# A change to a kernel

A Trainium2 kernel in raw Bass. Each change is traced through the code before it is run; then its result is given, and at the end why.

## The inputs

From the reference program:

~~~python
D_MODEL = 1024
BATCH = 1
SEQ = 256
DEPTH = 2
HEAD_DIM = 64
N_RET = 6
N_NSA = 6
N_KV = 2
HPG = N_NSA // N_KV
N_GM = 4
GM_DIM = 64
RET_W = N_RET * HEAD_DIM
NSA_W = N_NSA * HEAD_DIM
GM_W = N_GM * GM_DIM
MIX_W = RET_W + NSA_W + GM_W
RET_CHUNK = 128
CMP_LEN = 32
CMP_STRIDE = 16
SEL_BLOCK = 64
N_SEL = 16
WINDOW = 512
Q_BLOCK = 128
GM_CHUNK = 128
N_BUCKETS = 32
MAX_DISTANCE = 128
ROPE_THETA = 10000.0
D_FF = -(-8 * D_MODEL // (3 * 256)) * 256
SPLIT_SIZES = (RET_W, RET_W, RET_W, RET_W, NSA_W, 3 * 2 * N_KV * HEAD_DIM, 3 * N_NSA, 2 * GM_W)
IN_W = sum(SPLIT_SIZES)
EPS = 1e-6
BIG = 1e9
NEG = -1e30
DEPTH_2 = 1
D_MIX = D_MODEL
GLA_WIDTH = D_MIX // 2
S5_WIDTH = D_MIX - GLA_WIDTH
GLA_HEADS = 4
GLA_DV = GLA_WIDTH // GLA_HEADS
GLA_DK = GLA_DV // 2
GLA_LOWRANK = 16
GLA_TAU = 16.0
GLA_CHUNK = 64
S5_CH = 16
S5_GROUPS = S5_WIDTH // S5_CH
S5_STATE = 64
DT_MIN = 1e-3
DT_MAX = 1e-1
N_EXPERTS = 32
TOP_K = 4
D_FF_2 = D_MODEL
SWIGLU_ALPHA = 1.702
SWIGLU_LIMIT = 7.0
def setup_inputs(seed=0):
    out = dict(first_inputs(seed))
    for name, value in second_inputs(seed + 1).items():
        if name != "x":
            out[name + "_2"] = value
    return out
def setup_inputs(seed=0):
    import zlib
    import numpy as np
    out = dict(_drawn_inputs(seed))
    spreads = {}
    factors = {'nsa_q_gain': 8.0,
     'nsa_k_gain': 8.0,
     'gm_b': 3.543,
     'mix_post_g_2': 3.163,
     'ffn_post_g_2': 4.708,
     'b_alpha_2': 2.954,
     'gla_norm_g_2': 3.2,
     's5_lambda_re_2': 200.0,
     's5_lambda_im_2': 2.74,
     's5_log_dt_2': 2.872,
     's5_b_re_2': 13.504,
     's5_b_im_2': 10.036,
     's5_c_re_2': 3.508,
     's5_c_im_2': 3.536,
     's5_glu_b_2': 8.0,
     'router_b_2': 4.303,
     'exp_b_gu_2': 8.0,
     'exp_b_down_2': 8.0}
    for name, (base, spread) in spreads.items():
        noise = np.random.default_rng([zlib.crc32(name.encode()), seed]).standard_normal(out[name].shape)
        drawn = base * np.exp(spread * noise) if base else spread * noise
        out[name] = __import__('jax').numpy.asarray(drawn.astype(out[name].dtype))
    for name, factor in factors.items():
        out[name] = (out[name] * factor).astype(out[name].dtype)
    return out
~~~

## The kernel

This version passes the check below. Parts that the changes do not touch are left out, as marked.

~~~python
from contextlib import ExitStack
import numpy as np
import concourse.bass as bass
from concourse import mybir
F32 = mybir.dt.float32
I32 = mybir.dt.int32
U32 = mybir.dt.uint32
ALU = mybir.AluOpType
ACT = mybir.ActivationFunctionType
AX_X = mybir.AxisListType.X
P = 128
T, TT = 256, 2
D, KC = 1024, 8
DEPTH = 2
# ... lines 15 to 17 left out
HD, NH = 64, 6
# ... lines 19 to 21 left out
IN_W = W_GM + 512
# ... lines 23 to 26 left out
WIDTH = [sum(w for _, _, w in piece) for piece in PIECES]
# ... lines 28 to 30 left out
FF = 2816
FF_BLOCKS, FF_TILES = FF // 256, FF // 128
# ... lines 33 to 36 left out
K_ID, K_GAIN, K_FLIP, K_COS, K_SIN, K_DEC, K_TRI = 0, 128, 136, 264, 328, 392, 392 + 6 * 256
K_CM = K_TRI + 128
K_SUT, K_ONE, K_IOTA, K_E32, K_RST, K_SEL, K_GM = (K_CM + 32 + i for i in (0, 128, 256, 384, 416, 672, 800))
# ... lines 40 to 42 left out
K_ALL = K_EM + 128
# ... lines 44 to 103 left out
    def to(self, ins, sem, value):
        ins.then_inc(sem, 1)
        self.eng.wait_ge(sem, value)
# ... lines 107 to 112 left out
def stream_plan():
    layer = [("win", n) for n in range(5)] + [("cw1", 0)] + [("win", n) for n in range(5, WIN_BLOCKS)] + [("wout", n) for n in range(2)]
    for i in range(FF_BLOCKS):
        layer.append(("gu", i))
        if i % 2 == 1 or i == FF_BLOCKS - 1:
# ... lines 118 to 123 stand in the diff
def last_plan():
    keys = [("gu", 0), ("gu", 1), ("dn", 0), ("params", 0), ("ada", 0), ("ada", 1), ("gu", 2)]
    for i in range(1, MODS):
        keys.append(("gu", i + 2))
        if i % 2 == 0:
            keys.append(("dn", i // 2))
# ... lines 130 to 134 left out
LAST_SLOT = {("dn", 5): 4, ("win2", 0): 2, ("win2", 2): 1, ("win2", 1): 0, ("win2", 3): 0, ("wout2", 1): 1, ("wout2", 0): 0}
def place_loads():
    place, done = {}, [0] * RING
    for n, (key, l) in enumerate(LOADS):
# ... lines 139 to 141 left out
        if n < len(LAYER_LOADS):
            slot = n % LAYER_RING
        elif key in LAST_SLOT:
            slot = LAST_SLOT[key]
        elif kind == "gu":
            slot = 1 + i % 2
        else:
            slot = 0 if kind == "dn" else 4 + i % 2
# ... lines 150 to 152 left out
PLACE, LOADS_BEFORE = place_loads()
USES_BEFORE = [n + (s >= 2) for s, n in enumerate(LOADS_BEFORE)]
SUMS_BEFORE = USES_BEFORE[3] + 2
def counts_before(steps):
    at, out = 0, {}
    for name, n in steps:
# ... lines 159 to 164 stand in the diff
    ("sg_t", 1), ("o_sq", 2), ("ot_e", 1), ("gl_s", 4), ("w_s1_0", 2), ("w_s2_0", 2), ("w_s1_1", 2), ("w_h0", 1), ("w_lc", 1), ("w_l0", 1), ("w_s2_1", 2), ("w_h1", 1), ("w_l1", 1),
    ("m_exp", 1), ("m_gc", 1)])
DVE2 = counts_before([("u_ang", 1), ("u_cs", 1), ("u_cm", 1), ("x_add_0", 1), ("n_y_0", 1), ("x_add_1", 1), ("n_xn_1", 1),
    ("n_hd_1", 4), ("u_ed", 1), ("al_d", 1), ("al_b", 1), ("al_q", 1), ("sc_d", 2), ("st_d", 1), ("go_d", 2), ("s5_d", 1), ("w_x2_0", 2), ("w_x2_1", 2), ("w_h1", 1),
    ("m_ch", 1), ("m_top", 1), ("m_gd", 1), ("m_cnt", 1), ("m_tab", 1), ("r_done", 2)])
def program(nc, a, out, scratch):
    ctx = ExitStack()
    with ctx:
# ... lines 173 to 176 left out
        mega = sb("mega", [P, 4096 * RING + TT * D + TT * IN_W])
        ring = mega[:, 0:4096 * RING].rearrange("p (s n) -> p s n", s=RING)
        x = sb("x", [P, TT, D])
        xn = mega[:, 4096 * RING:4096 * RING + TT * D].rearrange("p (t d) -> p t d", t=TT)
        hT = sb("hT", [P, KC, T])
# ... lines 182 to 186 left out
        tenth = sb("tenth", [P, 4096])
        par = sb("par", [P, PC_N])
        bm = sb("bm", [P, NH, T])
        K = sb("K", [P, K_ALL])
        tmp = sb("tmp", [P, 1536])
        st = sb("st", [P, 256])
        sti = sb("sti", [P, 32], I32)
        hid = sb("hid", [64, 4, 60])
        kc = sb("kc", [32, 4, P])
# ... lines 196 to 198 left out
        PS = ctx.enter_context(nc.psum_tensor("PS", [P, 8, 512], F32))
        mix = xn
        hTf = hT[:, :, :].rearrange("p k t -> p (k t)")
        ws = ring[:, 4:6, :].rearrange("p s n -> p (s n)")
        mixT = ws[:, 0:2048].rearrange("p (k t) -> p k t", k=KC)
        S = [ws[:, 2048 + 384 * i:2432 + 384 * i] for i in range(4)]
# ... lines 205 to 209 left out
        hrep = ws[0:64, 7392:7482].rearrange("p (g r n) -> p g r n", g=2, r=3)
# ... lines 211 to 214 left out
        ident = K[:, K_ID:K_ID + P]
        tTf = late[:, 0:13 * T]
        act_T = [tTf[:, 512 * i:512 * i + 512] for i in range(2)]
        th_T = tTf[:, 1024:1536]
        gs_T = [tTf[:, 1536 + 512 * i:2048 + 512 * i] for i in range(2)]
# ... lines 220 to 225 stand in the diff
        g_row = pf[:, 2048:4096]
        p2 = pf[:, 4096:4096 + Q_N]
        g_ffn = K[:, K_DEC:K_DEC + 1024]
        junk = K[:, K_DEC + 1024:K_DEC + 1536]
# ... lines 230 to 274 left out
        def slot_of(r, s):
            at = (6 * r + s) % SLOTS
            if at >= 8:
                return late[:, 0:4096] if at == 8 else tenth[:]
            return mega[:, 4096 * at:4096 * at + 4096]
# ... lines 280 to 291 stand in the diff
        freed = [sem(f"freed{i}") for i in range(RING)]
        block = ctx.enter_context(nc.Block())
        def source(key, l):
# ... lines 295 to 309 left out
        def _(sp):
            sp.dma_start(x[:, 0, :], a["x"][0, 0:P, :]).then_inc(g.s_id, 16)
            for n, (key, l) in enumerate(LOADS):
                if key[0] == "params":
# ... lines 314 to 316 left out
                    sp.dma_start(g_row, a["ada_b_gates"].broadcast_to([P, 2048])).then_inc(g.r_row, 16)
                    sp.dma_start(post, a["post_gains"].broadcast_to([P, 2048])).then_inc(g.r_row, 16)
# ... lines 319 to 323 left out
                slot, use = PLACE[key, l]
                sp.wait_ge(freed[slot], use + 1)
                src, width = source_2(key) if key[0] in ("ada", "win2", "wout2") else source(key, l)
                if n == 0:
                    sp.dma_start(ring[:, slot, 0:width // 2], src[:, 0:width // 2]).then_inc(g.r_ssm, 16)
                    sp.dma_start(x[:, 1, :], a["x"][0, P:2 * P, :]).then_inc(g.s_x, 16)
                    sp.dma_start(ring[:, slot, width // 2:width], src[:, width // 2:width]).then_inc(landed[slot], 16)
                    continue
                if n == LAYER_RING - 1:
                    sp.wait_ge(g.s_b0, 1)
                    sp.dma_start(scratch, brow).then_inc(g.s_b1, 16)
                    sp.dma_start(K[:, K_FLIP:K_ALL], a["constants"][:, K_FLIP:K_ALL]).then_inc(g.s_k, 16)
                    sp.wait_ge(g.s_b1, 16)
                    rows = bass.AP(scratch.tensor, 0, [[1, P], [512, NH], [1, T]])
                    sp.dma_start(bias_in.rearrange("p (h t) -> p h t", h=NH), rows).then_inc(g.s_b2, 16)
# ... lines 339 to 370 left out
        def _(act):
# ... lines 372 to 382 left out
            for l in range(DEPTH):
                def turned(done, n, t, gain):
                    for c in range(4, 8):
                        ins = nc.scalar.activation(hT[:, c, P * t:P * t + P], PS[:, 5 + 2 * t, P * (c - 4):P * (c - 4) + P], ACT.Copy,
                                                   scale=gain[:, c:c + 1])
# ... lines 388 to 408 left out
                def keys_turned(br, bank):
                    for gr in range(2):
                        for h2 in range(2):
                            rows = slice(64 * gr, 64 * gr + 64)
                            ins = nc.scalar.activation(tT[64 * h2:64 * h2 + 64, 9 + 2 * br + gr, :], PS[rows, bank, 0:256], ACT.Copy,
                                                       scale=par[rows, PC_KG + 1 + br:PC_KG + 2 + br])
# ... lines 415 to 418 left out
                def exps(p):
                    for i in range(2):
                        c = 2 * p + i
                        act.wait_ge(g.s_sd, l * 12 + c + 1)
# ... lines 423 to 427 left out
                def probs(c):
                    act.wait_ge(g.s_tp, l * 12 + c + 1)
                    if c >= 2:
                        act.wait_ge(g.s_pv, l * 12 + c - 1)
# ... lines 432 to 434 left out
                act.wait_ge(g.s_pd, l * 7 + 2)
                link.to(nc.scalar.activation(st[:, 0:36].rearrange("p (t c) -> p t c", t=TT), proj[:, :, NG:NG + 18], ACT.Tanh, scale=0.5),
                        g.s_gt, l + 1)
                act.wait_ge(g.s_tq, l + 1)
                keys_turned(0, 3)
                act.wait_ge(g.s_tk, l + 1)
# ... lines 441 to 457 left out
                probs(8)
                probs(9)
# ... lines 460 to 466 stand in the diff
                act.wait_ge(g.s_g1, l + 1)
                link.to(nc.scalar.activation(tmp[:, 0:1024], tmp[:, 0:1024], ACT.Tanh, scale=GELU_A), g.s_g2, l + 1)
                act.wait_ge(g.s_c10, l + 1)
                link.to(nc.scalar.activation(pcm[:], pcm[:], ACT.Exp), g.s_c11, l + 1)
# ... lines 471 to 476 left out
                act.wait_ge(g.s_pd, l * 7 + 7)
# ... lines 478 to 482 left out
                for t in range(TT):
                    act.wait_ge(g.s_mr, TT * l + t + 1)
                    link.to(nc.scalar.activation(mixT[:, 0:3, P * t:P * t + P], PS[:, 7 - t, 0:384].rearrange("p (k t) -> p k t", k=3), ACT.Copy),
                            g.s_mre, TT * l + t + 1)
                for t in range(TT):
                    act.wait_ge(g.s_xt2, TT * l + t + 1)
                    turned(g.s_ha2, TT * l, t, par[:, PC_FFN:PC_FFN + 8])
                act.wait_ge(g.s_hd2, TT * l + 2)
# ... lines 491 to 502 stand in the diff
                    if l == DEPTH - 1 and i == 0:
                        act.wait_ge(g.r_par, 16)
                        link.to(nc.scalar.activation(cs, p2[:, Q_C:Q_C + 8], ACT.Tanh, scale=0.5), g.act2, ACT2["c_th"] + 1)
# ... lines 506 to 515 left out
                act.wait_ge(g.s_dn, l * FF_BLOCKS + FF_BLOCKS)
                act.sem_inc(freed[PLACE[("dn", FF_BLOCKS // 2), l][0]], 1)
# ... lines 518 to 602 left out
            for q in range(4):
                link.to(nc.scalar.activation(yw[:, 256 * q:256 * q + 256], PS[:, q // 2, 256 * (q % 2):256 * (q % 2) + 256], ACT.Tanh,
                                             scale=0.25, bias=s5v[:, GLB][:, q:q + 1]), g.act2, ACT2["gl_s"] + q + 1)
# ... lines 606 to 663 left out
        def _(v):
# ... lines 665 to 690 left out
            def modulated(m):
                for i in range(2):
                    n = 2 * m + i
                    slot, use = PLACE[("ada", n), 1]
# ... lines 695 to 697 left out
                    wt = ring[:, slot, :].rearrange("p (k n) -> p k n", k=KC)
# ... lines 699 to 785 left out
            for l in range(DEPTH):
                def turned(done, n, t, gain):
# ... lines 788 to 806 left out
                def weighted(p):
                    for i in range(2):
                        c = 2 * p + i
                        br, h = c // NH, c % NH
                        v.wait_ge(g.s_ex, l * 12 + c + 1)
# ... lines 812 to 816 left out
                if l == 0:
                    v.wait_ge(g.s_xt, 1)
                    turned(g.s_hd, 0, 0, K[:, K_GAIN:K_GAIN + 8])
                    row_squares(0)
                    v.wait_ge(g.s_x, 16)
                    row_squares(1)
                    v.wait_ge(g.s_xt, 2)
                    turned(g.s_hd, 0, 1, K[:, K_GAIN:K_GAIN + 8])
                    v.wait_ge(g.s_b3, 1)
                    v.wait_ge(g.s_oh, 32)
                    link.to(v.tensor_tensor(brow, PS[0:NH, 2, :], oh[0:NH, 512:1024], ALU.add), g.s_b0, 1)
                else:
                    v.wait_ge(g.s_par, 16 * l + 16)
                    for t in range(TT):
                        v.wait_ge(g.s_xt, TT * l + t + 1)
# ... lines 832 to 834 left out
                v.sem_inc(g.s_y, 1)
                projected(0)
                v.wait_ge(g.s_pa, l * 7 + 1)
# ... lines 838 to 845 left out
                v.wait_ge(g.s_pa, l * 7 + 2)
# ... lines 847 to 850 left out
                link.to(v.tensor_tensor(tb[:, :, 10, :].rearrange("p t (c d) -> p t c d", d=HD), kw.rearrange("p t (h d) -> p t h d", d=HD),
                                        y, ALU.mult), g.s_n2, l + 1)
                if l == 0:
                    v.wait_ge(g.s_par, 16)
                    v.wait_ge(g.s_k, 16)
                v.wait_ge(g.s_tq, l + 1)
                qg = par[:, PC_QG:PC_QG + 1]
# ... lines 858 to 867 stand in the diff
                biased(1)
                weighted(1)
                biased(2)
# ... lines 871 to 876 left out
                v.wait_ge(g.s_t0, l + 1)
                for gr in range(2):
                    for h2 in range(2):
                        rows, half = slice(64 * gr, 64 * gr + 64), slice(64 * h2, 64 * h2 + 64)
                        src = PS[rows, 5, :].rearrange("p (j c) -> p j c", j=2)[:, :, 16 * h2:16 * h2 + 240].rearrange("p j (i m) -> p j i m", m=16)
                        pe = par[half, PC_PE:PC_PE + 32].rearrange("p (j m) -> p j m", j=2).unsqueeze(2).broadcast_to([64, 2, NCMP, 16])
                        ins = v.tensor_tensor(blocks[half, :, gr, :].rearrange("p j (i m) -> p j i m", m=16), src, pe, ALU.add)
                        if gr + h2 == 2:
                            link.to(ins, g.s_e3, l + 1)
                        else:
                            link(ins)
# ... lines 888 to 904 stand in the diff
                link(v.scalar_tensor_tensor(u, z, GELU_B, z, ALU.mult, ALU.mult))
# ... lines 906 to 912 stand in the diff
                link(v.tensor_tensor(kc[0:30, 1, 0:64], kc[0:30, 0, 0:64], kc[0:30, 0, 0:64], ALU.mult))
# ... lines 914 to 920 stand in the diff
                    link(v.tensor_tensor(RS[h][:, 0:256], PS[:, 2 + h % 2, 0:256], dec, ALU.mult))
# ... lines 922 to 928 stand in the diff
                                                 par[:, PC_KG:PC_KG + 1], K[:, K_BDK + 3 * gr:K_BDK + 3 * gr + 3].unsqueeze(2).broadcast_to([P, 3, NCMP]),
                                                 ALU.mult, ALU.mult)
                    if gr == 0:
                        link(ins)
                    else:
                        link.to(ins, g.s_c8, l + 1)
# ... lines 935 to 942 left out
                v.wait_ge(g.s_c9, l + 1)
# ... lines 944 to 951 left out
                v.wait_ge(g.s_c11, l + 1)
# ... lines 953 to 985 left out
                for t in range(TT):
                    v.wait_ge(g.s_wo, TT * l + t + 1)
                    if t == 1:
                        v.sem_inc(freed[PLACE[("wout", 1), l][0]], 1)
                        if l == DEPTH - 1:
                            v.sem_inc(freed[4], 1)
                            v.sem_inc(freed[5], 1)
# ... lines 993 to 1004 left out
                rsqrt(mean_eps(2, D), 2, dst=y_ff)
                for t in range(TT):
                    ins = v.tensor_scalar(diag[:, t, :], ident, y_ff[:, t:t + 1], None, ALU.mult)
                    if t == 0:
                        link(ins)
                    else:
# ... lines 1011 to 1026 stand in the diff
                        beside(i)
                if l == DEPTH - 1:
                    break
                for t in range(TT):
                    if t == 0:
                        v.wait_ge(g.s_df, l + 1)
                    else:
                        v.wait_ge(g.s_dn, l * FF_BLOCKS + FF_BLOCKS)
# ... lines 1035 to 1053 left out
            v.wait_ge(g.s_dn, DEPTH * FF_BLOCKS)
# ... lines 1055 to 1061 left out
            def rotated(q):
# ... lines 1063 to 1067 left out
                if q == 0:
                    v.wait_ge(freed[4], LOADS_BEFORE[4] + 1)
# ... lines 1070 to 1234 left out
            def modulated(ch, value):
                v.wait_ge(g.m_xt, value)
                to = xg.rearrange("p (c h n) -> p c h n", c=4, h=2)
                scale, bias = (m.rearrange("p (h c) -> p c h", h=2).unsqueeze(3).broadcast_to([P, 4, 2, 64]) for m in (gain_f, shift_f))
# ... lines 1239 to 1306 left out
        def _(pe):
            def arrived(key, l):
                slot, use = PLACE[key, l]
                pe.wait_ge(landed[slot], 16 * use + 16)
                return ring[:, slot, :]
# ... lines 1312 to 1321 left out
            def summed(m):
                for i in range(2):
                    pe.wait_ge(g.d_acc, 2 * m + i + 1)
                    bank = 4 + 2 * ((m + 1) % 2) + i
# ... lines 1326 to 1339 left out
            for l in range(DEPTH):
# ... lines 1341 to 1347 left out
                def first_rows():
                    w0 = ring[:, PLACE[("win", 0), 0][0], 0:KC * WIDTH[0]].rearrange("p (k n) -> p k n", k=KC)
                    def part(t, ks):
# ... lines 1351 to 1366 left out
                def projection():
                    for b in range(1 if l == 0 else 0, WIN_BLOCKS):
                        wt = arrived(("win", b), l)[:, 0:KC * WIDTH[b]].rearrange("p (k n) -> p k n", k=KC)
# ... lines 1370 to 1386 left out
                def turn_queries():
                    pe.wait_ge(g.s_n1, l + 1)
                    for c in range(4):
                        for t in range(TT):
                            bank, o = ((4, 0), (4, 256), (5, 0), (3, 0))[c]
# ... lines 1392 to 1398 left out
                def scores(p):
# ... lines 1400 to 1402 left out
                    else:
                        pe.wait_ge(g.s_sd, l * 12 + 2 * p)
# ... lines 1405 to 1412 left out
                    for i in range(2):
                        pe.matmul(PS[:, 2 + i, 256:384], qs[i][:, 0:128], ks[i][:, 0:128], start=True, stop=True).then_inc(g.s_sc, 1)
                def turn(c):
                    pe.wait_ge(g.s_sw, l * 12 + c + 1)
                    if c >= 1:
                        pe.wait_ge(g.s_pt, l * 12 + c)
                    for b, o in ((2, 0), (0, 128), (1, 256)):
                        ins = pe.transpose(PS[:, 4, o:o + P], S[c % 4][:, P * b:P * b + P], ident)
                    ins.then_inc(g.s_tp, 1)
                def values(p):
                    pe.wait_ge(g.s_pt, l * 12 + 2 * p + 2)
# ... lines 1424 to 1429 left out
                    first = p // 3 == 0 and p % 3 in (0, 2)
                    for i, (rows, bank, o) in enumerate(at):
                        pe.matmul(PS[rows, bank, o:o + 256], vs[i][0], PT[i][:, 0:256], start=first, stop=False, skip_group_check=True)
                    for i, (rows, bank, o) in enumerate(at):
                        pe.matmul(PS[rows, bank, o + 128:o + 256], vs[i][1], PT[i][:, 256:384], start=False, stop=False,
                                  skip_group_check=True).then_inc(g.s_pv, 1)
                def turn_compressed():
                    pe.wait_ge(g.s_pd, l * 7 + 4)
                    pe.wait_ge(g.s_pa, l * 7 + 4)
# ... lines 1439 to 1442 left out
                    ins.then_inc(g.s_t0, 1)
                def compress():
                    pe.wait_ge(g.s_e3, l + 1)
                    cw1 = arrived(("cw1", 0), l)[:, 0:2048].rearrange("p (j m e) -> p j m e", j=2, m=16)
                    for j in range(2):
                        bj = blocks[:, j, :, :].rearrange("p g (i m) -> p (g i) m", m=16)
                        for m in range(16):
# ... lines 1450 to 1462 stand in the diff
                        for hp in range(3):
                            o = NCMP * (NH * t + 2 * hp)
                            ins = pe.matmul(PS[:, 5, o:o + 30], tT[:, 6 + hp, P * t:P * t + P], kbd[:, 2 * hp:2 * hp + 2, :], start=True, stop=True)
                    ins.then_inc(g.s_c9, 1)
# ... lines 1467 to 1477 left out
                def turn_rotated():
                    pe.wait_ge(g.s_rope, 2 * l + 2)
                    pe.wait_ge(g.s_sd, l * 12 + 12)
                    pe.wait_ge(g.s_pt, l * 12 + 12)
# ... lines 1482 to 1496 left out
                def ret_out(h):
                    pe.wait_ge(g.s_rd, l * NH + h + 1)
                    if h == 0:
                        pe.wait_ge(g.s_pd, l * 7 + 6)
                        pe.wait_ge(g.s_pa, l * 7 + 6)
# ... lines 1502 to 1530 left out
                def mixed(t, tiles, nhs=(0, 1)):
                    for nh in nhs:
                        wt = arrived(("wout", nh), l).rearrange("p (k n) -> p k n", k=KC)
                        for k in tiles:
                            ins = pe.matmul(PS[:, t + 2 * nh, :], mixT[:, k, P * t:P * t + P], wt[:, k, :], start=k == 3, stop=k == 2)
                        if 2 in tiles and t == 1 and nh == 0:
                            ins.then_inc(freed[PLACE[("wout", 0), l][0]], 1)
# ... lines 1538 to 1544 left out
                if l == 0:
                    project(6)
                    pe.wait_ge(g.s_b2, 16)
                    pe.wait_ge(g.s_k, 16)
                    pe.wait_ge(g.s_eq, 1)
# ... lines 1550 to 1558 stand in the diff
                project(2)
                for p in range(7):
                    if p < 6:
# ... lines 1562 to 1595 left out
                pe.wait_ge(g.s_pd, l * 7 + 7)
                pe.wait_ge(g.s_pa, l * 7 + 7)
# ... lines 1598 to 1606 left out
                for t in range(TT):
                    pe.wait_ge(g.s_mre, TT * l + t + 1)
                    mixed(t, (0, 1, 2)).then_inc(g.s_wo, 1)
# ... lines 1610 to 1645 stand in the diff
                        wd = arrived(("dn", c // 2), l).rearrange("p (f n) -> p f n", f=4)
                        pe.wait_ge(g.s_actv, l * FF_BLOCKS + c + 1)
                        for t in range(TT):
# ... lines 1649 to 1655 stand in the diff
                        ins.then_inc(g.s_dn, 1)
            def landed_2(key):
                return arrived(key, 1).rearrange("p (k n) -> p k n", k=KC)
            def turn_rows(t, first, done):
# ... lines 1660 to 1662 left out
            def rows(key, t, bank, ks):
                wt = landed_2(key)
# ... lines 1665 to 1667 left out
            def columns(key, f, bank, at):
                wt = landed_2(key)
# ... lines 1670 to 1672 left out
            def inputs(q):
# ... lines 1674 to 1676 left out
                for j in range(4):
                    part = slice(32 * j, 32 * j + 32)
# ... lines 1679 to 1785 left out
            for pair in range(2):
                for c in (1, 2, 3):
                    for h in (2 * pair, 2 * pair + 1):
                        half, part = slice(64 * (h % 2), 64 * (h % 2) + 64), slice(64 * (c % 2), 64 * (c % 2) + 64)
# ... lines 1790 to 1813 left out
            def mixed_2(t, nh, ks):
                wt = landed_2(("wout2", nh))
# ... lines 1816 to 2068 left out
def layouts(i):
# ... lines 2070 to 2080 left out
    gu = f["w_gate_up"].reshape(DEPTH, D, 2, FF_BLOCKS, 256).transpose(0, 1, 3, 2, 4).reshape(DEPTH, D, FF_BLOCKS * 512)
# ... lines 2082 to 2088 left out
        rows = slice(64 * half, 64 * half + 64)
# ... lines 2090 to 2100 left out
    w2 = f["w_in_2"][0]
# ... lines 2102 to 2134 left out
        tile, rows, half = g // 8, 16 * (g % 8), 64 * (g % 2)
# ... lines 2136 to 2151 left out
~~~

## The check

Each version is built for the chip and then run in the instruction-level simulator with its race detector on. The run must end, and the outputs must be finite and agree with the reference within bounds. A version can fail by a data race, a semaphore race, a deadlock, NaN or inf, wrong values, a read of memory that it has not written, or a refusal by the build. The simulator fills memory that was never written with NaN and refuses most reads of bytes that still belong to an earlier tile.

## Change 1, to the kernel above

~~~diff
--- before.py
+++ after.py
@@ -118,6 +118,8 @@
             layer.append(("dn", i // 2))
     return layer
 RING, LAYER_RING = 6, 4
+FAST_LAYERS = 1
+FIRST, SIXTH, FIFTH, SEVENTH, THIRD, SECOND, FOURTH = range(1, 8)
 MODS = 6
 FIRST_ORDER = (3, 2, 4, 5, 0, 1)
 SLOTS, SLOT_TURNS = 10, 5
@@ -159,6 +161,8 @@
         out[name] = at
         at += n
     return out
+def blocks_before(l):
+    return min(l, FAST_LAYERS) + max(l - FAST_LAYERS, 0) * FF_BLOCKS
 PE2 = counts_before([("n_t", 2), ("al_p", 1), ("al_m", 1), ("ke_p", 1), ("sc_p", 1), ("dl_p", 1), ("o_p", 1), ("ot_p", 1), ("gl_p", 1),
     ("w_o", 4), ("w_t0", 1), ("w_lc", 1), ("w_lr0", 1), ("w_t1", 2), ("w_ls0", 1), ("w_lr1", 1), ("w_ls1", 1), ("m_rk", 1), ("m_gp", 1), ("m_bd", 1)])
 ACT2 = counts_before([("c_th", 1), ("u_dt", 1), ("u_sin", 1), ("n_sq", 1), ("n_xa", 1), ("n_sq1", 1), ("n_ha", 1), ("n_hb", 1), ("n_hc", 4), ("al_e", 1), ("al_l", 1), ("al_ln", 1), ("al_x", 1), ("ke_e", 1),
@@ -220,6 +224,15 @@
         us_T = tTf[:, 2560:3072]
         rows_R = tTf[:, 3072:3328]
         y_in, y_ff = st[:, 240:242], st[:, 242:244]
+        hs = mega[:, 4096 * RING:4096 * RING + TT * D].rearrange("p (k t) -> p k t", k=KC)
+        tok = [[hs[:, 4 * kh:4 * kh + 4, P * t:P * t + P] for kh in range(2)] for t in range(TT)]
+        tsum1, tsum2, tsum3, tsum4 = (m.rearrange("p (k t) -> p k t", k=4) for m in (tenth[:, 3072:3584], tenth[:, 3584:4096], tmp[:, 512:1024], tmp[:, 1024:1536]))
+        wsum1, wsum2, wsum4 = (tenth[:, 1024 * i:1024 * i + 1024].rearrange("p (k n) -> p k n", k=4) for i in range(3))
+        e1, e5, e6, p16, p167 = (hTf[:, 256 * i:256 * i + 256] for i in range(5))
+        gate_1 = gs_T[1][:, 0:256]
+        def quarters(i, l):
+            wt = ring[:, PLACE[("gu", i), l][0], :].rearrange("p (k n) -> p k n", k=KC)
+            return [[wt[:, 4 * kh:4 * kh + 4, 256 * nh:256 * nh + 256] for nh in range(2)] for kh in range(2)]
         diag = tmp[:, 0:256].rearrange("p (t c) -> p t c", t=TT)
         pf = proj[:, :, :].rearrange("p t c -> p (t c)")
         post = pf[:, 0:2048]
@@ -280,12 +293,12 @@
         normed = hTf.rearrange("p (t n) -> p t n", t=TT)
         tmp2 = tmp[:, 0:1024]
         hot8, gated8 = (tmp[:, 576 + 256 * i:832 + 256 * i].rearrange("p (t k e) -> p t k e", t=TT, k=4) for i in range(2))
-        names = """s_dve s_act s_x s_id s_k s_oh s_par s_b0 s_b1 s_b2 s_b3 s_b4 s_bm s_tab s_xf s_xt s_hd s_ha s_y s_pj s_pd s_pa s_n1 s_n2 s_tq s_tk s_eq
-            s_ek s_gt s_gh s_sc s_sd s_ex s_sw s_tp s_pt s_pv s_t0 s_e3 s_c1 s_c2 s_c3 s_c4 s_c5 s_c6 s_bv s_c7 s_c8 s_c9 s_c10 s_c11
+        names = """s_dve s_act s_x s_id s_k s_oh s_par s_b0 s_b1 s_b2 s_b3   s_tab s_xf s_xt s_hd s_ha s_y s_pj s_pd s_pa s_n1 s_n2 s_tq s_tk s_eq
+            s_ek s_gt  s_sc s_sd s_ex s_sw s_tp s_pt s_pv s_t0 s_e3 s_c1 s_c2 s_c3      s_c8 s_c9 s_c10 s_c11
             s_c12 s_c13 s_c14 s_c15 s_na s_nb s_rope s_t1 s_e1 s_rs s_rd s_rp s_rq s_rg s_rm s_g1 s_g2 s_g3 s_ws s_gp s_gm s_mg s_mge
             s_mr s_mre s_wo s_xa s_xt2 s_hd2 s_ha2 s_dg s_rb s_re s_gu s_gr s_pf s_th s_actv s_dn s_df s_out r_par r_ssm r_row r_glu
             d_acc d_ps d_ev u_p u_ea qk_p qk_e vo_p vo_e u_de u_e u_bu u_bd u_sc u_pd u_c u_y y_g1 y_g2 y_gd u_pl u_pa m_bg m_p m_xg m_xr
-            m_xt m_xge m_w m_hw m_pw m_pwe m_gate m_gs m_th m_a m_at m_ate m_y m_ye m_s m_es m_dve m_f m_fs pe2 act2 dve2""".split()
+            m_xt m_xge h_s t_w p_p e_e e_x s_v s_gv m_w m_hw m_pw m_pwe m_gate m_gs m_th m_a m_at m_ate m_y m_ye m_s m_es m_dve m_f m_fs pe2 act2 dve2""".split()
         sems = {n: sem(n) for n in names}
         g = type("Semaphores", (), sems)
         landed = [sem(f"landed{i}") for i in range(RING)]
@@ -460,7 +473,7 @@
                 probs(10)
                 projected(4)
                 probs(11)
-                act.wait_ge(g.s_c2, l + 1)
+                act.wait_ge(g.s_c2, 3 * l + 1)
                 link.to(nc.scalar.activation(hid[:, 1, :], hid[:, 1, :], ACT.Tanh, scale=GELU_A), g.s_c3, l + 1)
                 act.wait_ge(g.s_t1, l + 1)
                 link.to(nc.scalar.activation(tT[:, 0:6, :].rearrange("p (b c) t -> p b (c t)", b=3), PS[:, 2:5, :], ACT.Copy), g.s_e1, l + 1)
@@ -491,12 +504,29 @@
                 if l + 1 < DEPTH:
                     act.dma_start(par[:], a["layer_params"][l + 1]).then_inc(g.s_par, 16)
                 act.wait_ge(g.s_rb, l + 1)
-                link.to(nc.scalar.activation(rows_R, PS[:, 7, 0:256], ACT.Copy), g.s_re, l + 1)
+                link.to(nc.scalar.activation(rows_R, PS[:, 5 if l < FAST_LAYERS else 7, 0:256], ACT.Copy), g.s_re, l + 1)
                 for i in range(FF_BLOCKS):
+                    if l < FAST_LAYERS and i >= 1:
+                        n = l * (FF_BLOCKS - 1) + i - 1
+                        for j, (product, bank, copy) in enumerate(((FIRST, 4, e1), (SIXTH, 6, e6), (FIFTH, 5, e5))):
+                            act.wait_ge(g.p_p, 7 * n + product)
+                            if j == 0 and n >= 1:
+                                act.wait_ge(g.e_x, n)
+                            link.to(nc.scalar.activation(copy, PS[:, bank, 0:256], ACT.Copy), g.e_e, 3 * n + j + 1)
+                        act.wait_ge(g.p_p, 7 * n + SECOND)
+                        act.wait_ge(g.s_actv, l * FF_BLOCKS + i)
+                        link.to(nc.scalar.activation(th_T[:, 0:256], PS[:, 4, 0:256], ACT.Tanh, scale=0.5), g.s_th, l * (2 * FF_BLOCKS - 1) + 2 * i)
+                        act.wait_ge(g.s_gr, l * FF_BLOCKS + i + 1)
+                        act.sem_inc(freed[PLACE[("gu", i), l][0]], 1)
+                        link.to(nc.scalar.activation(th_T[:, 256:512], gate_1, ACT.Tanh, scale=0.5), g.s_th, l * (2 * FF_BLOCKS - 1) + 2 * i + 1)
+                        if i % 2 == 0:
+                            act.wait_ge(g.s_dn, l * FF_BLOCKS + i)
+                            act.sem_inc(freed[PLACE[("dn", (i - 1) // 2), l][0]], 1)
+                        continue
                     act.wait_ge(g.s_gr, l * FF_BLOCKS + i + 1)
                     if i >= 1:
                         act.wait_ge(g.s_actv, l * FF_BLOCKS + i)
-                    link.to(nc.scalar.activation(th_T, gs_T[i % 2], ACT.Tanh, scale=0.5), g.s_th, l * FF_BLOCKS + i + 1)
+                    link.to(nc.scalar.activation(th_T, gs_T[i % 2], ACT.Tanh, scale=0.5), g.s_th, l * (2 * FF_BLOCKS - 1) + i + 1)
                     if i % 2 == 0 and i >= 2:
                         act.wait_ge(g.s_dn, l * FF_BLOCKS + i)
                         act.sem_inc(freed[PLACE[("dn", (i - 1) // 2), l][0]], 1)
@@ -858,10 +888,10 @@
                 link(v.tensor_scalar(tT[:, 6:8, :].rearrange("p a t -> p (a t)"), PS[:, 4, :], qg, HD ** -0.5, ALU.mult, ALU.mult))
                 link.to(v.tensor_scalar(tT[:, 8, :], PS[:, 5, 0:256], qg, HD ** -0.5, ALU.mult, ALU.mult), g.s_eq, l + 1)
                 v.wait_ge(g.s_gt, l + 1)
-                link.to(v.tensor_scalar(st[:, 0:36], st[:, 0:36], 0.5, 0.5, ALU.mult, ALU.add), g.s_gh, l + 1)
+                link(v.tensor_scalar(st[:, 0:36], st[:, 0:36], 0.5, 0.5, ALU.mult, ALU.add))
                 if l == 0:
-                    v.wait_ge(g.s_b4, 1)
-                    link.to(v.tensor_copy(bm[:].rearrange("p (a b) t -> p a (b t)", a=3), PS[:, 2:5, :]), g.s_bm, 1)
+                    v.wait_ge(g.s_b3, 2)
+                    link.to(v.tensor_copy(bm[:].rearrange("p (a b) t -> p a (b t)", a=3), PS[:, 2:5, :]), g.s_b0, 2)
                 projected(2)
                 biased(0)
                 weighted(0)
@@ -888,17 +918,17 @@
                 projected(4)
                 biased(5)
                 weighted(5)
-                v.wait_ge(g.s_c1, l + 1)
+                v.wait_ge(g.s_c1, 3 * l + 1)
                 v.sem_inc(freed[PLACE[("cw1", 0), l][0]], 1)
                 link(v.tensor_copy(hid[:, 0, :], PS[0:64, 5, 0:60]))
                 link(v.tensor_tensor(hid[:, 1, :], hid[:, 0, :], hid[:, 0, :], ALU.mult))
                 link(v.tensor_scalar(hid[:, 1, :], hid[:, 1, :], GELU_B, 1.0, ALU.mult, ALU.add))
-                link.to(v.tensor_tensor(hid[:, 1, :], hid[:, 1, :], hid[:, 0, :], ALU.mult), g.s_c2, l + 1)
+                link.to(v.tensor_tensor(hid[:, 1, :], hid[:, 1, :], hid[:, 0, :], ALU.mult), g.s_c2, 3 * l + 1)
                 v.wait_ge(g.s_c3, l + 1)
                 link(v.tensor_scalar(hid[:, 1, :], hid[:, 1, :], 0.5, 0.5, ALU.mult, ALU.add))
                 link(v.tensor_tensor(hid[:, 2, 0:30], hid[:, 1, 0:30], hid[:, 0, 0:30], ALU.mult))
                 h0, h1 = (hid[:, i, 30:60].rearrange("p (g n) -> p g n", g=2).unsqueeze(2).broadcast_to([64, 2, 3, NCMP]) for i in range(2))
-                link.to(v.tensor_tensor(hrep, h1, h0, ALU.mult), g.s_c4, l + 1)
+                link.to(v.tensor_tensor(hrep, h1, h0, ALU.mult), g.s_c2, 3 * l + 2)
                 v.wait_ge(g.s_pa, l * 7 + 5)
                 z = proj[:, :, GM:GM + 512]
                 u = tmp[:, 0:1024].rearrange("p (t c) -> p t c", t=TT)
@@ -906,7 +936,7 @@
                 link.to(v.scalar_tensor_tensor(u, u, 1.0, z, ALU.add, ALU.mult), g.s_g1, l + 1)
                 v.wait_ge(g.s_g2, l + 1)
                 link(v.scalar_tensor_tensor(z, u, 1.0, z, ALU.add, ALU.mult))
-                v.wait_ge(g.s_c5, l + 1)
+                v.wait_ge(g.s_c1, 3 * l + 2)
                 link(v.tensor_tensor(vbd, PS[0:90, 5, 64:128].unsqueeze(1).broadcast_to([90, NH, HD]),
                                      K[0:90, K_BDV:K_BDV + 6].unsqueeze(2).broadcast_to([90, NH, HD]), ALU.mult))
                 link(v.tensor_copy(kc[0:30, 0, 0:64], PS[0:30, 5, 0:64]))
@@ -914,7 +944,7 @@
                 link(v.tensor_reduce(st[0:30, 208:209], kc[0:30, 1, 0:64], AX_X, ALU.add))
                 y = rsqrt(mean_eps(1, HD, 30), 1, 30)
                 link(v.tensor_scalar(kc[0:30, 2, 0:64], kc[0:30, 0, 0:64], y, None, ALU.mult))
-                link.to(v.tensor_scalar(kc[0:30, 2, 64:128], kc[0:30, 0, 0:64], y, None, ALU.mult), g.s_c6, l + 1)
+                link.to(v.tensor_scalar(kc[0:30, 2, 64:128], kc[0:30, 0, 0:64], y, None, ALU.mult), g.s_c2, 3 * l + 3)
                 def decayed(h):
                     v.wait_ge(g.s_rs, l * NH + h + 1)
                     dec = K[:, K_DEC + h * T:K_DEC + (h + 1) * T]
@@ -922,7 +952,7 @@
                     link.to(v.tensor_tensor(RS[h][:, 256:384], PS[:, 2 + h % 2, 256:384], dec[:, 0:128], ALU.mult), g.s_rd, l * NH + h + 1)
                 decayed(0)
                 decayed(1)
-                v.wait_ge(g.s_c7, l + 1)
+                v.wait_ge(g.s_c1, 3 * l + 3)
                 for gr in range(2):
                     heads = slice(3 * gr, 3 * gr + 3)
                     ins = v.scalar_tensor_tensor(kbd[:, heads, :], PS[:, 5, NCMP * gr:NCMP * gr + NCMP].unsqueeze(1).broadcast_to([P, 3, NCMP]),
@@ -1011,16 +1041,71 @@
                         link.to(ins, g.s_dg, l + 1)
                 v.wait_ge(g.s_re, l + 1)
                 rows = rows_R.unsqueeze(1).broadcast_to([P, 2, T])
+                def weight_sums(i, which):
+                    n = 4 * (l * (FF_BLOCKS - 1) + i - 1)
+                    (b11, b12), (b21, b22) = quarters(i, l)
+                    if 1 in which:
+                        slot, use = PLACE[("gu", i), l]
+                        v.wait_ge(landed[slot], 16 * use + 16)
+                        link.to(v.tensor_tensor(wsum1, b12, b11, ALU.subtract), g.t_w, n + 1)
+                        link.to(v.tensor_tensor(wsum2, b22, wsum1, ALU.subtract), g.t_w, n + 2)
+                    if 3 in which:
+                        link.to(v.tensor_tensor(b12, b22, b12, ALU.subtract), g.t_w, n + 3)
+                        link.to(v.tensor_tensor(wsum4, b21, wsum2, ALU.subtract), g.t_w, n + 4)
+                def fast_block(i):
+                    n = l * (FF_BLOCKS - 1) + i - 1
+                    us0, us1 = us_T[:, 0:256], us_T[:, 256:512]
+                    v.wait_ge(g.e_e, 3 * n + 2)
+                    link(v.tensor_tensor(p16, e1, e6, ALU.add))
+                    v.wait_ge(g.p_p, 7 * n + SEVENTH)
+                    link.to(v.tensor_tensor(p167, PS[:, 6, 0:256], e1, ALU.add), g.s_v, n + 1)
+                    v.wait_ge(g.e_e, 3 * n + 3)
+                    link(v.tensor_tensor(us1, p167, e5, ALU.add))
+                    v.wait_ge(g.p_p, 7 * n + THIRD)
+                    link(v.tensor_tensor(us0, PS[:, 5, 0:256], p16, ALU.add))
+                    v.wait_ge(g.s_th, l * (2 * FF_BLOCKS - 1) + 2 * i)
+                    link(v.scalar_tensor_tensor(th_T[:, 0:256], th_T[:, 0:256], 1.0, PS[:, 4, 0:256], ALU.add, ALU.mult))
+                    v.wait_ge(g.p_p, 7 * n + FOURTH)
+                    link.to(v.tensor_tensor(gate_1, PS[:, 6, 0:256], e1, ALU.add), g.s_gr, l * FF_BLOCKS + i + 1)
+                    v.sem_inc(g.e_x, 1)
+                    v.wait_ge(g.s_th, l * (2 * FF_BLOCKS - 1) + 2 * i + 1)
+                    link(v.scalar_tensor_tensor(th_T[:, 256:512], th_T[:, 256:512], 1.0, gate_1, ALU.add, ALU.mult))
+                    if i >= 2:
+                        v.wait_ge(g.s_dn, l * FF_BLOCKS + i - 1)
+                    link.to(v.scalar_tensor_tensor(act_T[i % 2], th_T, 0.5, us_T, ALU.mult, ALU.mult), g.s_actv, l * FF_BLOCKS + i + 1)
+                    if i + 1 < FF_BLOCKS:
+                        weight_sums(i + 1, (1, 3))
                 for i in range(FF_BLOCKS):
                     n = l * FF_BLOCKS + i
-                    v.wait_ge(g.s_gu, n + 1)
+                    if l < FAST_LAYERS and i >= 1:
+                        fast_block(i)
+                        continue
+                    v.wait_ge(g.s_gu, blocks_before(l) + i + 1)
+                    if l < FAST_LAYERS:
+                        gp, upp = (PS[:, 4 + 3 * j, :].rearrange("p (f t) -> p f t", f=2) for j in range(2))
+                        link.to(v.tensor_tensor(gs_T[0].rearrange("p (f t) -> p f t", f=2), gp, rows, ALU.mult), g.s_gr, n + 1)
+                        m = 5 * l
+                        link.to(v.tensor_tensor(hs, hT[:, :, :], rows_R.unsqueeze(1).broadcast_to([P, KC, T]), ALU.mult), g.h_s, m + 1)
+                        link.to(v.tensor_tensor(tsum1, tok[1][0], tok[1][1], ALU.add), g.h_s, m + 2)
+                        link.to(v.tensor_tensor(tsum2, tsum1, tok[0][0], ALU.subtract), g.h_s, m + 3)
+                        weight_sums(1, (1,))
+                        link.to(v.tensor_tensor(tsum3, tok[0][0], tok[1][0], ALU.subtract), g.h_s, m + 4)
+                        link.to(v.tensor_tensor(tsum4, tok[0][1], tsum2, ALU.subtract), g.h_s, m + 5)
+                        weight_sums(1, (3,))
+                        v.wait_ge(g.s_gv, l + 1)
+                        v.sem_inc(freed[PLACE[("gu", i), l][0]], 1)
+                        link.to(v.tensor_tensor(us_T.rearrange("p (f t) -> p f t", f=2), upp, rows, ALU.mult), g.s_pf, blocks_before(l) + 1)
+                        v.wait_ge(g.s_th, l * (2 * FF_BLOCKS - 1) + 1)
+                        link(v.scalar_tensor_tensor(gs_T[0], th_T, 1.0, gs_T[0], ALU.add, ALU.mult))
+                        link.to(v.scalar_tensor_tensor(act_T[0], gs_T[0], 0.5, us_T, ALU.mult, ALU.mult), g.s_actv, n + 1)
+                        continue
                     v.sem_inc(freed[PLACE[("gu", i), l][0]], 1)
                     gp, upp = (PS[:, 4 + 2 * (i % 2) + j, :].rearrange("p (f t) -> p f t", f=2) for j in range(2))
                     link.to(v.tensor_tensor(gs_T[i % 2].rearrange("p (f t) -> p f t", f=2), gp, rows, ALU.mult), g.s_gr, n + 1)
-                    link.to(v.tensor_tensor(us_T.rearrange("p (f t) -> p f t", f=2), upp, rows, ALU.mult), g.s_pf, n + 1)
+                    link.to(v.tensor_tensor(us_T.rearrange("p (f t) -> p f t", f=2), upp, rows, ALU.mult), g.s_pf, blocks_before(l) + i + 1)
                     if i >= 2:
                         v.wait_ge(g.s_dn, n - 1)
-                    v.wait_ge(g.s_th, n + 1)
+                    v.wait_ge(g.s_th, l * (2 * FF_BLOCKS - 1) + i + 1)
                     link(v.scalar_tensor_tensor(gs_T[i % 2], th_T, 1.0, gs_T[i % 2], ALU.add, ALU.mult))
                     link.to(v.scalar_tensor_tensor(act_T[i % 2], gs_T[i % 2], 0.5, us_T, ALU.mult, ALU.mult), g.s_actv, n + 1)
                     if l == DEPTH - 1:
@@ -1450,13 +1535,13 @@
                             ins = pe.matmul(PS[0:64, 5, 30 * j:30 * j + 30], cw1[:, j, m, :], bj[:, :, m], start=m == 0, stop=m == 15)
                     ins.then_inc(g.s_c1, 1)
                 def compress_out():
-                    pe.wait_ge(g.s_c4, l + 1)
+                    pe.wait_ge(g.s_c2, 3 * l + 2)
                     w2 = par[0:64, PC_W2:PC_W2 + 128].rearrange("p (j e) -> p j e", j=2)
                     pe.matmul(PS[0:30, 5, 0:64], hid[:, 2, 0:30], w2[:, 0, :], start=True, stop=True)
-                    pe.matmul(PS[0:90, 5, 64:128], hrep.rearrange("p g r n -> p (g r n)"), w2[:, 1, :], start=True, stop=True).then_inc(g.s_c5, 1)
+                    pe.matmul(PS[0:90, 5, 64:128], hrep.rearrange("p g r n -> p (g r n)"), w2[:, 1, :], start=True, stop=True).then_inc(g.s_c1, 1)
                 def compressed_keys():
-                    pe.wait_ge(g.s_c6, l + 1)
-                    pe.transpose(PS[:, 5, 0:30], kc[0:30, 2, :], ident[0:30, 0:30]).then_inc(g.s_c7, 1)
+                    pe.wait_ge(g.s_c2, 3 * l + 3)
+                    pe.transpose(PS[:, 5, 0:30], kc[0:30, 2, :], ident[0:30, 0:30]).then_inc(g.s_c1, 1)
                 def compressed_scores():
                     pe.wait_ge(g.s_c8, l + 1)
                     for t in range(TT):
@@ -1550,9 +1635,9 @@
                     pe.wait_ge(g.s_ek, 1)
                     for i in range(3):
                         ins = pe.matmul(PS[:, 2 + i, :], K[:, K_FLIP:K_FLIP + P], bias_in[:, 512 * i:512 * i + 512], start=True, stop=True)
-                    ins.then_inc(g.s_b4, 1)
+                    ins.then_inc(g.s_b3, 1)
                     project(2)
-                    pe.wait_ge(g.s_bm, 1)
+                    pe.wait_ge(g.s_b0, 2)
                 else:
                     project(8)
                 turn_window_keys()
@@ -1610,36 +1695,75 @@
                 for t in range(TT):
                     pe.wait_ge(g.s_xa, TT * l + t + 1)
                     turn_x(t, g.s_xt2)
+                def fast_block(i):
+                    n = l * (FF_BLOCKS - 1) + i - 1
+                    arrived(("gu", i), l)
+                    (b11, b12), (b21, b22) = quarters(i, l)
+                    (a11, a12), (a21, a22) = tok
+                    def product(left, right, bank, first):
+                        for f in range(2):
+                            for k in range(4):
+                                ins = pe.matmul(PS[:, bank, P * f:P * f + P], right[:, k, P * f:P * f + P], left[:, k, :],
+                                                start=first and f + k == 0, stop=not first and k == 3, skip_group_check=True)
+                        ins.then_inc(g.p_p, 1)
+                    if i >= 2:
+                        pe.wait_ge(g.s_actv, l * FF_BLOCKS + i)
+                    pe.wait_ge(g.h_s, 5 * l + 1)
+                    product(a11, b11, 4, True)
+                    pe.wait_ge(g.h_s, 5 * l + 3)
+                    pe.wait_ge(g.t_w, 4 * n + 2)
+                    product(tsum2, wsum2, 6, True)
+                    pe.wait_ge(g.t_w, 4 * n + 1)
+                    product(tsum1, wsum1, 5, True)
+                    pe.wait_ge(g.h_s, 5 * l + 4)
+                    pe.wait_ge(g.t_w, 4 * n + 3)
+                    pe.wait_ge(g.e_e, 3 * n + 2)
+                    product(tsum3, b12, 6, False)
+                    pe.wait_ge(g.h_s, 5 * l + 5)
+                    pe.wait_ge(g.e_e, 3 * n + 3)
+                    product(tsum4, b22, 5, False)
+                    product(a12, b21, 4, False)
+                    pe.wait_ge(g.t_w, 4 * n + 4)
+                    pe.wait_ge(g.s_v, n + 1)
+                    product(a22, wsum4, 6, False)
                 for i in range(FF_BLOCKS + 1):
-                    if i < FF_BLOCKS:
+                    fast = l < FAST_LAYERS
+                    if fast and 1 <= i < FF_BLOCKS:
+                        if i == 1:
+                            pe.wait_ge(g.s_re, l + 1)
+                        fast_block(i)
+                    elif i < FF_BLOCKS:
                         wt = arrived(("gu", i), l).rearrange("p (k n) -> p k n", k=KC)
                         if i == 1:
                             pe.wait_ge(g.s_re, l + 1)
                         if i >= 2:
-                            pe.wait_ge(g.s_pf, l * FF_BLOCKS + i - 1)
+                            pe.wait_ge(g.s_pf, blocks_before(l) + i - 1)
                         if l == DEPTH - 1 and 3 <= i < 3 + MODS:
                             pe.wait_ge(g.d_ev, i - 2)
                         for part in range(2):
+                            bank = 4 + 3 * part if fast else 4 + 2 * (i % 2) + part
                             for f in range(2):
                                 if i == 0 and part == 0 and f == 0:
                                     for t in range(TT):
                                         pe.wait_ge(g.s_hd2, TT * l + t + 1)
                                         pe.wait_ge(g.s_ha2, TT * l + t + 1)
                                         for k in range(KC):
-                                            ins = pe.matmul(PS[:, 4, P * t:P * t + P], wt[:, k, 0:P], hT[:, k, P * t:P * t + P],
+                                            ins = pe.matmul(PS[:, bank, P * t:P * t + P], wt[:, k, 0:P], hT[:, k, P * t:P * t + P],
                                                             start=k == 0, stop=k == KC - 1)
                                     continue
                                 for k in range(KC):
-                                    ins = pe.matmul(PS[:, 4 + 2 * (i % 2) + part, 256 * f:256 * f + 256], wt[:, k, 256 * part + 128 * f:256 * part + 128 * f + 128],
+                                    ins = pe.matmul(PS[:, bank, 256 * f:256 * f + 256], wt[:, k, 256 * part + 128 * f:256 * part + 128 * f + 128],
                                                     hT[:, k, :], start=k == 0, stop=k == KC - 1)
+                            if fast and part == 0:
+                                ins.then_inc(g.s_gu, 1)
                             if i == 0 and part == 0:
                                 pe.wait_ge(g.s_dg, l + 1)
                                 for t in range(TT):
-                                    turned = pe.matmul(PS[:, 7, P * t:P * t + P], K[:, K_ONE:K_ONE + P], diag[:, t, :], start=True, stop=True)
+                                    turned = pe.matmul(PS[:, 5 if fast else 7, P * t:P * t + P], K[:, K_ONE:K_ONE + P], diag[:, t, :], start=True, stop=True)
                                 turned.then_inc(g.s_rb, 1)
-                        ins.then_inc(g.s_gu, 1)
+                        ins.then_inc(g.s_gv if fast else g.s_gu, 1)
                     if l == DEPTH - 1 and 2 <= i < 2 + MODS:
-                        pe.wait_ge(g.s_pf, l * FF_BLOCKS + i)
+                        pe.wait_ge(g.s_pf, blocks_before(l) + i)
                         summed(i - 2)
                     if i >= 1:
                         c = i - 1
@@ -1649,7 +1773,8 @@
                             for nh in range(2):
                                 for f in range(2):
                                     ft = 2 * c + f
-                                    ins = pe.matmul(PS[:, 2 * t + nh, :], act_T[c % 2][:, 256 * f + 128 * t:256 * f + 128 * t + 128],
+                                    o = 256 * t + 128 * f if fast and c >= 1 else 256 * f + 128 * t
+                                    ins = pe.matmul(PS[:, 2 * t + nh, :], act_T[c % 2][:, o:o + 128],
                                                     wd[:, ft % 4, 512 * nh:512 * nh + 512], start=ft == 0, stop=ft == FF_TILES - 1)
                             if t == 0 and c == FF_BLOCKS - 1:
                                 ins.then_inc(g.s_df, 1)
~~~

### Trace

1. Hunks in order.
- Constants: `FAST_LAYERS = 1`, product ranks FIRST=1, SIXTH=2, FIFTH=3, SEVENTH=4, THIRD=5, SECOND=6, FOURTH=7; `blocks_before`.
- Views: `hs` on the xn part of mega; `tsum*` in tenth 3072:4096 and tmp 512:1536; `wsum*` in tenth 0:3072; `e1 e5 e6 p16 p167` in hTf 0:1280; `gate_1` on gs_T[1]; `quarters` of a ring slot.
- Names: b4, bm, gh, c4, c5, c6, bv, c7 leave; h_s, t_w, p_p, e_e, e_x, s_v, s_gv enter. Eight out, seven in.
- Scalar engine: s_c2 renumbered, rows_R copied from bank 5, fast branch, s_th renumbered.
- Vector engine: s_gh, s_b4, s_bm replaced; c chain merged; `weight_sums`, `fast_block`, and a new i=0 body.
- PE: merged c/b semaphores, seven-product `fast_block`, banks 4/7 for block 0, s_gv, down-projection offset `o`.

2. Is the algebra right? Sums: tsum1=A21+A22, tsum2=tsum1−A11, tsum3=A11−A21, tsum4=A12−tsum2. Weights: wsum1=B12−B11, wsum2=B22−wsum1, b12 becomes B22−B12, wsum4=B21−wsum2. This is Winograd's form with the fourth product's sign flipped.
Bank 4: P1+P2=C11. Bank 6: P6, +P7, +P4. Bank 5: P5+P3. `us1` = P6+P7+P1+P5 = C22; `us0` = P5+P3+P1+P6 = C12; `gate_1` = P6+P7+P4+P1 = C21. All four match, with nh=0 the gate and nh=1 the up half.

3. Layout: each product writes feature rows, columns 128f + token. us_T is then [t][f][128], and PE reads `256 * t + 128 * f` for c>=1. Block 0 keeps (f t) and its own offset 256f+128t, chosen by `fast and c >= 1`. Row scaling enters through `hs`; block 0 multiplies by rows itself. No double scaling.

4. Do the accumulate flags survive? `start=first and f + k == 0` clears bank 4 once; f=1, k=0 finds clear bits and overwrites, as the Trainium skill's PSUM page describes for `first_mm` used once per bank. Later products pass start False and add onto set bits. P7 closes with stop, then P4 adds; last_mm has no effect on bits, and `skip_group_check=True` covers the group check. Scalar engine reads mid-group are synchronised, which the same page allows.

5. PSUM conflicts for i=1 (n=0). Bank 4: product 1 waits h_s 1, issued after the `gs_T[0]` read of bank 4. Bank 6: its transposed x was read before s_hd2/s_ha2 reached t=1, both waited on in block 0. Bank 5: `pe.wait_ge(g.s_re, l + 1)`.
Inside: P7 waits e_e 2 (e6 copied); P3 waits e_e 3; P2 follows, so e1 is copied; P4 waits s_v 1, after `p167` reads bank 6. The vector engine reads bank 5 after THIRD, bank 4 after s_th 2, bank 6 after FOURTH. The scalar engine has finished bank 4 by s_th 2.
For i=5 or i=10, PE first waits s_actv = i, posted after every PSUM read of block i−1.

6. Could the copies destroy hT while it is read? e1 is written after p_p 1. PE completes matmuls in order, so block 0's reads have finished; product 1 itself waited h_s 1, after `hs` read hT. In later blocks `act.wait_ge(g.e_x, n)` follows the `gate_1` read of e1, and e5 and e6 were consumed earlier on the linked vector queue. Closed.

7. th_T and gate_1: the first tanh waits s_actv l*11+i, after the last th_T read. gate_1 is rewritten only after the vector engine waited for the second tanh of the preceding block. act_T[i%2] waits s_dn ≥ i−1, i.e. down c=i−2. Good.

8. wsum and b12 rewrites. weight_sums(i+1) runs after the wait for p_p 7n+7, so PE has left wsum*. b12 changes at t_w 4n+3 after wsum1 has read it; P7 waits for that value. Product 1 reads only b11 meanwhile. `landed` is waited on by the vector engine before it reads the slot.

9. Ring deadlock? Loads run gu0,gu1,dn0,gu2,gu3,dn1,gu4,gu5,dn2,gu6… over four slots. gu2 needs wout1 (freed earlier). gu3 needs gu0, freed after s_gv in block 0. gu4 needs dn0, freed by the scalar engine at i=2 after s_dn 2; PE posts that after fast_block(2), while gu4 is first wanted at the end of vector fast_block(3). gu6 needs dn1, freed at i=4, wanted at the end of 5. gu10 needs dn3, freed at i=8, wanted at the end of 9. dn5 needs gu8 (four loads back), freed at i=8.
Does the new freeing engine free too early? It waits s_gr i+1, posted after FOURTH, so PE and vector reads and the b12 write are complete.

10. Counts. s_gu: block 0 posts 1 on part 0; layer 1 waits 1+i+1. s_gv: one post, one wait at 1. s_pf: 1 in layer 0; layer 1 PE at i waits 1+i−1, block i−2's value; `summed` waits 1+i, block i−1's. s_th: 1, then 2i and 2i+1 up to 21; layer 1 begins at 22 = 1*21+1. p_p reaches 70, e_e 30, t_w 40, h_s 5, each matching its waits.

11. Merged semaphores. s_c1 comes from PE at 3l+1, +2, +3; each later post depends on s_c2, itself posted by the vector engine in the same order. s_b3's second post follows the bias DMA, which follows s_b0 1; s_b0 2 follows s_b3 2. Each keeps one producer and every wait names a distinct stage. The removed s_gh post is replaced by `link`. Waits on removed names in omitted lines cannot be checked; none is printed.

12. Block 0's bank move: part 1 goes to bank 7 after both token halves were waited on; rows go to bank 5 after the same waits. Vector reads bank 4 on s_gu 1 while PE uses 7, so different banks. Bank 7 is read after s_gv. Clean.

13. Are the borrowed buffers free? hs overwrites mix after PE finished turning it (s_re follows all mixing on PE). tsum3/4 avoid diag at tmp 0:256. tenth is the tenth expert slot; when its first DMA is issued is left out. Those six-per-round loads mostly reuse the ring area, and the fast layer is layer 0, but this remains the least visible point. The new engine operands are fp32, from partition 0, with at most one PSUM input.

14. Weighing. No printed line yields a failure. The riskiest new accesses are the hTf copies over live hT, closed by p_p 1 behind h_s 1, and the in-place b12, closed by t_w 4n+3. The remaining doubt lies in omitted users of tenth, tmp and renumbered semaphores. The forecast is a pass.

Verdict before the run: it passes the check (chance of passing: 86 in 100).

### Result

The version passed the check. It also gave the right result on a Trainium2 chip.

## Why change 1 passed

A near version failed with a data race:

~~~text
PsumBankConflict: PSUM bank conflict (core 0): PE WRITE(PS) and the earlier DVE READ(PS) both use PSUM bank 4, partitions 0-31, and nothing orders them: the earlier instruction is DVE instruction #283 and engine PE is only synchronized with DVE instructions through #280.
[cut]
~~~

From that version to this one:

~~~diff
--- before.py
+++ after.py
@@ -1707,5 +1707,6 @@
                                                 start=first and f + k == 0, stop=not first and k == 3, skip_group_check=True)
                         ins.then_inc(g.p_p, 1)
-                    pe.wait_ge(g.s_actv, l * FF_BLOCKS + (i - 1 if i >= 2 else 0))
+                    if i >= 2:
+                        pe.wait_ge(g.s_actv, l * FF_BLOCKS + i)
                     pe.wait_ge(g.h_s, 5 * l + 1)
                     product(a11, b11, 4, True)
~~~

The tightest point is the handover of bank 4 between fast blocks. In `fast_block(i)` PE opens the bank with `product(a11, b11, 4, True)`. The vector engine reads bank 4 late in the previous block, when it forms `th_T[:, 0:256]`.

The guard is `pe.wait_ge(g.s_actv, l * FF_BLOCKS + i)`. Block i−1 posts exactly i, on the `act_T` write, after all its PSUM reads.

The near version waited for i−1. At i=2 that is 1, block 0's post. PE's down-projection wait had already required 1, so the line added nothing. `h_s` was long met, and PE's newest tie to the vector queue was `s_v`, posted on `p167`. The later reads of block 1 were unordered with the new write.

The message reports that pair: a PE write and a DVE read on bank 4, with PE synchronized only through #280 while the read is #283. Likely #280 is `p167` and #283 the `th_T` read, three vector operations later.

The deciding rule is in the message and on the skill's PSUM page: two engines' accesses to one bank and quadrant must be ordered.

Inside a block, `e_e`, `s_v` and `p_p` order the copies and adds around each reopened bank.

The trace in hindsight. The forecast was right. Step 5 decided it: PE waits `s_actv` = i, after every PSUM read of block i−1, which is the order the near version lacks. The step names this only for i=5 and i=10, while the code has the wait for every i ≥ 2, and i=2 is the first trip that needs it. Step 5's account of bank 6 before block 1 rested partly on left-out vector reads of the turned x. Steps 11 and 13 left open the users of removed semaphore names, `tenth` and `tmp`. The simulator pass settles these for the checker, and the correct chip run shows no harm there.

To carry over. When a loop body reopens a PSUM bank that another engine reads late in the previous trip, compute the wait value for the second trip and check that it names the previous block's post rather than one already required.
